# A change to a kernel

A Trainium2 kernel in raw Bass. Each change is traced through the code before it is run; then its result is given, and at the end why.

## The inputs

From the reference program:

~~~python
D_MODEL = 1024
BATCH = 1
SEQ = 512
DEPTH = 1
DEC_BATCH = 1
DEC_SEQ = 64
PAST_LEN = 1024
CHUNK = 64
Q_BLOCK = 128
FOX_HEADS = D_MODEL // 128
FOX_DH = 64
DIFF_HEADS = D_MODEL // 256
DIFF_DH = 64
FOX_W = FOX_HEADS * FOX_DH
DIFF_W = DIFF_HEADS * 2 * DIFF_DH
MIX_W = FOX_W + DIFF_W
IN_W = 3 * FOX_W + FOX_HEADS + 3 * DIFF_W
REL_BUCKETS = 32
REL_MAX_DIST = 128
PEER_HEADS = 8
PEER_KEYS = 128
PEER_EXPERTS = PEER_KEYS * PEER_KEYS
PEER_QDIM = 256
PEER_TOPK = 16
PEER_BLOCK = 128
LN_EPS = 1e-5
NEG_INF = -1e30
DEEP_ALPHA = (2 * DEPTH) ** 0.25
DEEP_BETA = (8 * DEPTH) ** -0.25
kernel_name = "hybrid_fox_diffattn_peer_stream_step"
_drawn_inputs = setup_inputs
def setup_inputs(seed: int = 0) -> dict:
    key = jax.random.key(seed)
    ks = jax.random.split(key, 32)
    f32 = jnp.float32
    nrm = lambda k, shape, s=1.0: jax.random.normal(k, shape, f32) * s
    col_scale = jnp.concatenate([
        jnp.ones((2 * FOX_W,), f32), jnp.full((FOX_W,), DEEP_BETA, f32),
        jnp.ones((FOX_HEADS + 2 * DIFF_W,), f32), jnp.full((DIFF_W,), DEEP_BETA, f32)])
    return {
        "x_prompt": nrm(ks[0], (BATCH, SEQ, D_MODEL)),
        "x_sample": nrm(ks[1], (DEC_BATCH, DEC_SEQ, D_MODEL)),
        "cache_fox_k": nrm(ks[2], (DEPTH, DEC_BATCH, PAST_LEN, FOX_HEADS, FOX_DH)),
        "cache_fox_v": nrm(ks[3], (DEPTH, DEC_BATCH, PAST_LEN, FOX_HEADS, FOX_DH), DEEP_BETA),
        "cache_fox_logf": jax.nn.log_sigmoid(jax.random.uniform(ks[4], (DEPTH, DEC_BATCH, PAST_LEN, FOX_HEADS), f32, 1.0, 5.0)),
        "cache_diff_k": nrm(ks[5], (DEPTH, DEC_BATCH, PAST_LEN, DIFF_HEADS, 2 * DIFF_DH)),
        "cache_diff_v": nrm(ks[6], (DEPTH, DEC_BATCH, PAST_LEN, DIFF_HEADS, 2 * DIFF_DH), DEEP_BETA),
        "w_in": nrm(ks[7], (DEPTH, D_MODEL, IN_W), D_MODEL ** -0.5) * col_scale,
        "b_f": jax.random.uniform(ks[8], (DEPTH, FOX_HEADS), f32, 1.0, 4.0),
        "lam_q1": nrm(ks[9], (DEPTH, DIFF_DH), 0.1),
        "lam_k1": nrm(ks[10], (DEPTH, DIFF_DH), 0.1),
        "lam_q2": nrm(ks[11], (DEPTH, DIFF_DH), 0.1),
        "lam_k2": nrm(ks[12], (DEPTH, DIFF_DH), 0.1),
        "subln_g": 1.0 + nrm(ks[13], (DEPTH, 2 * DIFF_DH), 0.02),
        "w_out": nrm(ks[14], (DEPTH, MIX_W, D_MODEL), MIX_W ** -0.5 * DEEP_BETA),
        "rel_bias": nrm(ks[15], (REL_BUCKETS, DIFF_HEADS), 0.5),
        "ln1_g": 1.0 + nrm(ks[16], (DEPTH, D_MODEL), 0.02),
        "ln1_b": nrm(ks[17], (DEPTH, D_MODEL), 0.02),
        "ln2_g": 1.0 + nrm(ks[18], (DEPTH, D_MODEL), 0.02),
        "ln2_b": nrm(ks[19], (DEPTH, D_MODEL), 0.02),
        "peer_wq": nrm(ks[20], (DEPTH, D_MODEL, PEER_HEADS * PEER_QDIM), D_MODEL ** -0.5),
        "peer_subkeys": nrm(ks[21], (DEPTH, PEER_HEADS, 2, PEER_KEYS, PEER_QDIM // 2), (PEER_QDIM // 2) ** -0.5),
        "peer_u": nrm(ks[22], (DEPTH, PEER_EXPERTS, D_MODEL), D_MODEL ** -0.5),
        "peer_v": nrm(ks[23], (DEPTH, PEER_EXPERTS, D_MODEL), DEEP_BETA),
    }
def setup_inputs(seed=0):
    import zlib
    import numpy as np
    out = dict(_drawn_inputs(seed))
    spreads = {}
    factors = {'cache_fox_logf': 12.473,
     'lam_q1': 3.017,
     'lam_k1': 4.803,
     'subln_g': 2.709,
     'ln2_g': 8.337,
     'ln2_b': 8.215,
     'cache_fox_k': 2.668}
    for name, (base, spread) in spreads.items():
        noise = np.random.default_rng([zlib.crc32(name.encode()), seed]).standard_normal(out[name].shape)
        drawn = base * np.exp(spread * noise) if base else spread * noise
        out[name] = __import__('jax').numpy.asarray(drawn.astype(out[name].dtype))
    for name, factor in factors.items():
        out[name] = (out[name] * factor).astype(out[name].dtype)
    return out
~~~

## The kernel

This version passes the check below. Parts that the changes do not touch are left out, as marked.

~~~python
from contextlib import ExitStack
import math
import numpy as np
import concourse.bass as bass
from concourse import mybir
ALU = mybir.AluOpType
ACT = mybir.ActivationFunctionType
AX = mybir.AxisListType
F32 = mybir.dt.float32
U32 = mybir.dt.uint32
P = 128
D = 1024
KT = D // P
SEQ, DEC, PAST = 512, 64, 1024
NBP = SEQ // P
NB = NBP + 1
FOX_HEADS, DH = 8, 64
GROUPS = 8
MATS = 2 * GROUPS
SKEYS = PAST + P
QSCALE = DH ** -0.5
MASKED = -1e30 / QSCALE
HEADS, NKEYS, TOPK = 8, 128, 16
HALVES = 2 * HEADS
CAND = TOPK * TOPK
SLOTS = HEADS * TOPK
NEG_MAX = -3.0e38
EPS = 1e-5
ALPHA = 2.0 ** 0.25
LAM_INIT = 0.8 - 0.6 * math.exp(-0.3 * 0)
BUCKETS, MAX_DIST = 32, 128
REACH = PAST + P
FLEN = REACH + SEQ
TPL = 2 * SEQ - P
PROMPT_PART = (REACH - (SEQ - P) - (P - 1), TPL + P - 1, P)
SAMPLE_PART = (P - (DEC - 1), PAST + DEC + DEC - 1, DEC)
SETUP_ROWS = 4
FCH = FLEN // SETUP_ROWS
SMP = NBP
LAST = NB - 1
WRING = 5
HELD = 4
X_STEPS, O_STEPS, W_STEPS = 13, 14, HEADS + 2
H_STEPS, O0_STEPS = 6, 9
def parts_of(p):
    return ((0, 1), (1, 3), (3, 8)) if p == 0 else ((0, 4), (4, 8)) if p == SMP else ((0, 8),)
def t_plan(p):
    plan, ends = [], {h1 - 1: n for n, (_, h1) in enumerate(parts_of(p))}
    rounds = [(r if r < HEADS else None, r - 1 if r else None) for r in range(HEADS + 1)]
    if p == 0:
        rounds = [(0, None), (None, 0), (1, None)] + rounds[2:]
    for r in rounds:
        plan += [("round", r, s) for s in range(4)]
        if r[1] in ends:
            plan += [("decode", ends[r[1]], s) for s in range(5)]
    return plan
def t0_marks():
    out = []
    for steps, lo, hi in ((4, -27.3, -27.0), (4, -26.9, -26.5), (5, -25.2, -24.8), (4, -24.5, -22.0), (4, -21.0, 2.0),
                          (4, 4.0, 7.0), (5, 7.0, 10.0), (25, 10.0, 38.0)):
        out += [lo + (k + 0.5) * (hi - lo) / steps for k in range(steps)]
    return out
PART_BASE = [sum(len(parts_of(q)) for q in range(p)) for p in range(NB + 1)]
def part_at(p, at):
    if p == SMP:
        return PART_BASE[NB]
    return PART_BASE[p] + 1 + next(n for n, (_, h1) in enumerate(parts_of(p)) if at < h1 * TOPK)
PART_STARTS = {(p, h0 * TOPK if p < SMP else 0) for p in range(NB) for h0, _ in parts_of(p)}
URING, VRING = 6, 6
U_MORE, V_MORE = ((368, 1), (438, 2)), ((360, 3), (430, 3))
D_MORE = ((432, 8),)
GRP = 4
MARKS = 16
DRING = 8
JSLOTS = NBP * SLOTS + DEC
U_LAG, H_LAG = 3, 2
D_LAG = U_LAG + H_LAG + GRP - 1
V_LAG = D_LAG + 3
V_AT = V_LAG - U_LAG
J_STEPS = JSLOTS + V_LAG
def part_of(k):
    return min(k // SLOTS, NBP)
def on_tensor(k):
    p = part_of(k)
    at = k - p * SLOTS
    if p == SMP:
        return True
    if at < 3:
        return False
    if 350 <= k < 380:
        return k % 2 == 0
    lo, hi = (52, 116) if p == SMP - 1 else (62, 122)
    return lo <= at < hi or k % 3 != 2
X_PSUM = 440
PE_COUNT = [0]
for _k in range(JSLOTS):
    PE_COUNT.append(PE_COUNT[-1] + on_tensor(_k))
def ring_plan(count, first, more):
    order, had, last, plan, n = list(range(first)), {}, {}, [], first
    more = dict(more)
    for k in range(count):
        if k in more:
            order = list(range(n, n + more[k])) + order
            n += more[k]
        b = order.pop(0)
        order.append(b)
        plan.append((b, last.get(b), had.get(b, 0)))
        last[b], had[b] = k, had.get(b, 0) + 1
    return plan
U_PLAN = ring_plan(JSLOTS, URING, U_MORE)
V_PLAN = ring_plan(JSLOTS, VRING, V_MORE)
D_PLAN = ring_plan(PE_COUNT[JSLOTS], DRING, [(PE_COUNT[k], n) for k, n in D_MORE])
U_BUFS, V_BUFS = (first + sum(n for _, n in more) for first, more in ((URING, U_MORE), (VRING, V_MORE)))
def nkeys(p):
    return PAST + DEC if p == SMP else (p + 1) * P
def rounds_of(p):
    t = -(-nkeys(p) // P)
    return [(c, min(4, t - c)) for c in range(0, t, 4)]
def mats(p):
    return GROUPS if p == SMP else MATS
def a_steps(p):
    return 3 * (GROUPS - 1) + 10 if p == SMP else MATS + 5
def a_end(p):
    return MATS * p + mats(p)
BAND = 32
BIAS_ROW = SEQ + P - 1
T_ROUNDS = [mats(p) * len(rounds_of(p)) for p in range(NB)]
BLOCK_1 = (1, 22), (22, 54), (54, 65), (65, 81), (70, 122)
BLOCKS = (-30, 6), (6, 46), (46, 60), (60, 78), (66, 121)
def mid_slots(p):
    x, a = (BLOCK_1 if p == 1 else BLOCKS)[0:2]
    return range((p - 1) * SLOTS + x[1], (p - 1) * SLOTS + a[1] - 4)
MID_OF = {k: p for p in range(1, SMP) for k in mid_slots(p)}
T_BASE = [sum(T_ROUNDS[:p]) for p in range(NB + 1)]
def spans():
    out = [("j", 0, J_STEPS, 0.0, float(J_STEPS))]
    for p in range(NB):
        if p == 0:
            x, a, o, w, t = (-100.0, -72.0), (-79.2, -45.0), (-45.0, -30.0), (-30.0, -20.0), (-27.3, 40.0)
            out.append(("h", 0, H_STEPS, -58.5, -46.0))
        elif p == SMP:
            x, a, o, w, t = (335.0, 361.0), (361.0, 403.0), (403.0, 417.0), (417.0, 433.0), (422.0, 488.0)
        else:
            x, a, o, w, t = ((p - 1) * SLOTS + np.array(BLOCK_1 if p == 1 else BLOCKS)).astype(float)
            out.append(("c", p, 1, x[1], x[1] + 1.0))
        out += [("x", p, X_STEPS) + tuple(x), ("a", p, a_steps(p)) + tuple(a), ("o", p, O_STEPS if p else O0_STEPS) + tuple(o),
                ("w", p, W_STEPS) + tuple(w), ("t", p, len(t_plan(p))) + tuple(t)]
        end = float(min((p + 1) * SLOTS, JSLOTS) + V_LAG)
        late = 4.0 if p == SMP - 1 else 0.0
        out.append(("f", p, 1, end + 1.0 + late, end + 2.0 + late))
        rows = 433.0 if p == SMP - 2 else end + 4.0 + late if p > SMP - 2 else (p + 1) * SLOTS + 78.0
        out.append(("n", p, 2, rows, rows + (3.0 if p in (1, SMP) else 10.0)))
    out.append(("c", 0, 2, 434.0, 446.0))
    return out
def weave(lanes):
    marks = []
    for name, p, steps, lo, hi in spans():
        marks += [(m, name, p) for m in (t0_marks() if (name, p) == ("t", 0) else
                                         [lo + (k + 0.5) * (hi - lo) / steps for k in range(steps)])]
    live = {}
    for _, name, p in sorted(marks):
        if name in lanes:
            if (name, p) not in live:
                live[name, p] = lanes[name](p)
            next(live[name, p])
    for lane in live.values():
        assert next(lane, None) is None
EARLY = 14
EARLY_AT = {("wo", 4): 6, ("wo", 5): 1, ("wo", 6): 1, ("wo", 7): 1, ("wq", 0): 1, ("wq", 1): 1, ("wq", 2): 1, ("wq", 3): 1, ("wq", 4): 1}
def x_tiles(p):
    return [("qk", i) for i in range(EARLY if p == 1 else 0, MATS)] + [("wv", i) for i in range(HELD, 8)]
def y_tiles(p):
    att = []
    if p == SMP:
        for g in range(GROUPS):
            att += [("ck", g), ("cv", g)]
    return att + [("wo", i) for i in range(KT)] + [("wq", i) for i in range(HALVES)]
STREAM = [(p,) + t for p in range(NB) for t in x_tiles(p) + y_tiles(p)]
WHERE = {t: n for n, t in enumerate(STREAM)}
def build(nc, a, o, scr):
    with ExitStack() as ctx:
        def sb(name, shape, dt=F32):
            return ctx.enter_context(nc.sbuf_tensor(name, shape, dt))
        def sem(name):
            return ctx.enter_context(nc.semaphore(name))
# ... lines 186 to 196 left out
        sub_k = sb("sub_k", [P, HALVES, NKEYS])
        x1 = [sb(f"x1_{n}", [P, D]) for n in range(3)]
        y_acc = [sb(f"y_acc{n}", [P, D]) for n in range(2)]
        stage = sb("stage", [P, 5 * SEQ])
# ... lines 201 to 206 left out
        mixT = stage[:, 3 * SEQ:3 * SEQ + D].rearrange("p (c q) -> p c q", q=P)
        mixT0 = x1[1][:, :].rearrange("p (c q) -> p c q", q=P)
        gt = stage[0:FOX_HEADS, 3 * SEQ:3 * SEQ + 6 * P].rearrange("p (c q) -> p c q", q=P)
        d_neg = sb("d_neg", [P, SKEYS])
# ... lines 211 to 213 left out
        NK = PAST + DEC
# ... lines 215 to 273 left out
        acc = ctx.enter_context(nc.psum_tensor("acc", [P, D], F32))
        mixer = ctx.enter_context(nc.psum_tensor("mixer", [P, 6 * 512], F32))
        ps_s, ps_o2, ps_t = mixer[:, 0:3 * 512], mixer[:, 3 * 512:5 * 512], mixer[:, 5 * 512:]
# ... lines 277 to 342 left out
        attn_read = sem("attn_read")
        ln_v = sem("ln_v")
        ln_r = sem("ln_r")
        x1_done = sem("x1_done")
        qh_done = sem("qh_done")
        qh_out = sem("qh_out")
        sc_done = sem("sc_done")
        sc_out = sem("sc_out")
        top_done = sem("top_done")
        gexp_done = sem("gexp_done")
        pick_done = sem("pick_done")
        idx_done = sem("idx_done")
        held_in = sem("held_in")
        u_in = [sem(f"u_in{n}") for n in range(U_BUFS)]
        v_in = [sem(f"v_in{n}") for n in range(V_BUFS)]
        u_used = sem("u_used")
        gelu_done = sem("gelu_done")
        coef_done = sem("coef_done")
        diag_done = sem("diag_done")
        vP_used = sem("vP_used")
        vD_used = sem("vD_used")
        acc_made = sem("acc_made")
        x_copied = sem("x_copied")
        x_placed = sem("x_placed")
        acc_read = sem("acc_read")
        ln2_row = sem("ln2_row")
        ln2_v = sem("ln2_v")
        ln2_r = sem("ln2_r")
        y_done = sem("y_done")
        out_k = sem("out_k")
        out_v = sem("out_v")
        out_lf = [sem(f"out_lf{n}") for n in range(2)]
        out_y = [sem(f"out_y{n}") for n in range(2)]
        dve_link = sem("dve_link")
        def wait(eng, semaphore, value):
            if value > 0:
                eng.wait_ge(semaphore, value)
        class Chain:
            def __init__(self, eng, semaphore):
                self.eng, self.sem, self.n = eng, semaphore, 0
            def link(self, ins):
                self.n += 1
                ins.then_inc(self.sem, 1)
                self.eng.wait_ge(self.sem, self.n)
        def slot(p, kind, i):
            return wring[:, WHERE[(p, kind, i)] % WRING, :]
        def landed(pe, p, kind, i):
            if p == 1 and kind == "qk" and i < EARLY:
                pe.wait_ge(early_in[i], 16)
                return early[i]
            n = WHERE[(p, kind, i)]
            pe.wait_ge(w_in[n % WRING], 16 * (n // WRING + 1))
            return wring[:, n % WRING, :]
        def on_scalar(m):
            return m < FOX_HEADS or m % 2 == 0
        def head_out(eng, p, m):
            if p == SMP:
                eng.wait_ge(oA_out, 12 * SMP + m + 1)
            elif on_scalar(m):
                eng.wait_ge(oA_out, 12 * p + (m + 1 if m < FOX_HEADS else FOX_HEADS + (m - FOX_HEADS) // 2 + 1))
            else:
                eng.wait_ge(oD_out, 4 * p + (m - FOX_HEADS) // 2 + 1)
        def row_added(eng, k):
            if on_tensor(k):
                eng.wait_ge(vP_used, PE_COUNT[k + 1])
            else:
                eng.wait_ge(vD_used, k + 1 - PE_COUNT[k + 1])
        def keys_gone(eng):
            eng.wait_ge(o_done, MATS * SMP)
            eng.wait_ge(out_k, 16 * SMP)
            eng.wait_ge(out_v, 16 * SMP)
# ... lines 414 to 428 left out
        def x_sync(sp, p):
            wait(sp, wo_done, KT * p)
            sp.dma_start(xT[:, :, :].rearrange("p c q -> p (c q)"), a["xT"][p * P:(p + 1) * P, :]).then_inc(xT_in, 16)
            if p == SMP:
# ... lines 433 to 448 left out
        def sample_bias(sp, h):
            if h >= 2:
                sp.wait_ge(max_done, MATS * SMP + FOX_HEADS // 2 + h - 1)
            _, n_, copies = SAMPLE_PART
            src = bass.AP(scr["srows"].tensor, h * copies * (n_ + 1) + copies - 1, [[n_, DEC], [1, PAST + DEC]])
            for r in (0, DEC):
                sp.dma_start(bias_s[1 + h % 2][r:r + DEC, 0:PAST + DEC], src).then_inc(sbias_in[h % 2], 16)
# ... lines 456 to 492 left out
        def y_store(sp, p):
            frames = DEC if p == SMP else P
            sp.wait_ge(y_done, p + 1)
            sp.dma_start(o["y"][p * P:p * P + frames, :], y_acc[p % 2][0:frames, :]).then_inc(out_y[p % 2], 16)
        def norm_row(pe, row, banks):
            for hf, bank in enumerate(banks):
                last = pe.matmul(bank, ident[64:96, 64 + row:65 + row].broadcast_to([32, P]),
                                 d_neg[64:96, hf * 512:(hf + 1) * 512], start=True, stop=True)
            return last
        def wide_row(pe, row, hf, bank):
            return pe.matmul(bank, ident[:, 64 + row:65 + row].broadcast_to([P, P]), d_neg[:, hf * 512:(hf + 1) * 512],
                             start=True, stop=True)
        def keep_warm(pe, n):
            for _ in range(n):
                pe.matmul(ps_t[:, :], ident[:, :], d_neg[:, 0:512], start=True, stop=True)
        def bias_rows(pe, rows):
            pe.wait_ge(s_rel, 32)
            for c in rows:
                wait(pe, s_rowc, c - 1)
                pe.matmul(ps_s[0:4, c % 2 * 512:c % 2 * 512 + FCH], relb, onehot_r[:, c * FCH:(c + 1) * FCH], start=True, stop=True)\
                    .then_inc(s_row, 1)
        def x_tensor(pe, p):
            frames = DEC if p == SMP else P
            pe.wait_ge(xT_in, 16 * (p + 1))
            wait(pe, qh_out, HEADS * p)
            wait(pe, t_out, T_BASE[p])
            wait(pe, y_done, p - 2)
            for t in range(MATS):
                if t == (1 if p == 0 else 0):
# ... lines 522 to 541 left out
                w = (held[:, j, :] if j < HELD else landed(pe, p, "wv", j)).rearrange("p (c n) -> p c n", n=512)
                hf = j // 4
                if j % 4 == 0:
                    pe.wait_ge(k_out, 2 * p + hf + 1)
                for c in range(2):
                    k = 2 * (j % 4) + c
                    last = pe.matmul(ps_o[0:frames, hf, :], xT[:, k, 0:frames], w[:, c, :], start=k == 0, stop=k == KT - 1)
                last.then_inc(v_done, 1)
                if j % 2:
                    yield
            yield
        def turned(p, n):
            return ps_o[:, 0, :] if p == SMP and n % 2 else ps_t[:, :]
        def head_sums(p, m, width):
            return ps_o[:, 1 if p else m % 2, 0:width]
        def ready(pe, p):
            pe.wait_ge(q_out, 4 * (p + 1))
            pe.wait_ge(k_out, 2 * (p + 1))
            pe.wait_ge(d_done, p + 1)
            if p == 0:
                pe.wait_ge(s_pad, 1)
                pe.wait_ge(s_made, 6)
                pe.wait_ge(ln_in, 16)
            wait(pe, sc_out, HEADS * p)
        def a_tensor(pe, p):
            nk, tb = nkeys(p), T_BASE[p]
            def scores(m):
                if not 0 <= m < MATS:
                    return
                g_, half, fox = m // 2, m % 2, m < FOX_HEADS
                if m == 0:
                    ready(pe, p)
                if m >= 2:
                    pe.wait_ge(max_done, MATS * p + m - 1)
                dst = ps_s[:, m % 2 * 512:m % 2 * 512 + nk]
                last = pe.matmul(dst, q_pad[:, g_, half, :], kT[:, g_, 0:nk], start=True, stop=not fox)
                if fox:
                    last = pe.matmul(dst, ident[:, m:m + 1].broadcast_to([P, P]), d_neg[:, 0:nk], start=False, stop=True)
                last.then_inc(s_done, 1)
            def transposes(m):
                if not 0 <= m < MATS:
                    return
                pe.wait_ge(exp_done, MATS * p + m + 1)
                wait(pe, t_out, tb + m)
                for j in range(nk // P):
                    last = pe.transpose(turned(p, m)[:, j * P:(j + 1) * P], logit_p[m % 3][:, j * P:(j + 1) * P], ident[:, :])
                last.then_inc(t_done, 1)
            def attend(m):
                if not 0 <= m < MATS:
                    return
                pe.wait_ge(t_out, tb + m + 1)
                if m == 0:
                    pe.wait_ge(v_out, 2 * (p + 1))
                if p and m:
                    head_out(pe, p, m - 1)
                elif m >= 2:
                    head_out(pe, p, m - 2)
                width = DH if m < FOX_HEADS else P
                col = m * DH if m < FOX_HEADS else m // 2 * P
                for c in range(nk // P):
                    last = pe.matmul(head_sums(p, m, width), pT2[m % 2][:, c, :], vS[:, c, col:col + width],
                                     start=c == 0, stop=c == nk // P - 1)
                last.then_inc(o_done, 1)
            for t in range(a_steps(p)):
                scores(t)
                transposes(t - 3)
                attend(t - 4)
                yield
        def sample_tensor(pe, p):
            nk, rounds, tb = nkeys(p), rounds_of(p), T_BASE[p]
            nr = len(rounds)
            def scores(g_):
                if not 0 <= g_ < GROUPS:
                    return
                fox = g_ < FOX_HEADS // 2
                if g_ == 0:
                    ready(pe, p)
                else:
                    pe.wait_ge(max_done, MATS * p + g_)
                landed(pe, p, "ck", g_)
                for c in range(0, nk, 512):
                    n = min(512, nk - c)
                    keys = slot(p, "ck", g_)[:, c:c + n] if c < PAST else kTs[:, g_, 0:n]
                    last = pe.matmul(ps_s[:, c:c + n], q_pair[:, g_, DEC:DEC + P], keys, start=True, stop=not fox)
                    if fox:
                        last = pe.matmul(ps_s[:, c:c + n], pairs[:, g_, :], d_neg[32:32 + FOX_HEADS, c:c + n], start=False, stop=True)
                last.then_inc(s_done, 1)
            def transposes(g_, r):
# ... lines 630 to 633 left out
                c0, n = rounds[r]
                wait(pe, t_out, tb + nr * g_ + r - 1)
                for j in range(n):
                    at = (c0 + j) * P
# ... lines 638 to 663 left out
        def h_tensor(pe, _):
            pe.wait_ge(oA_out, FOX_HEADS)
            for c in range(4):
                last = pe.transpose(ps_s[:, D + c * P:D + (c + 1) * P], x1[0][:, c * P:(c + 1) * P], ident[:, :])
            last.then_inc(mixF_done, 1)
            yield
            yield
            pe.wait_ge(mixF_out, 1)
            for c in range(4):
                wo_tile(pe, 0, c, mixT0, acc_p)
                yield
        def wo_tile(pe, p, c, mix, sums):
            w = landed(pe, p, "wo", c)
            for hf in range(2):
                last = pe.matmul(sums[hf], mix[:, c, :], w[:, hf * 512:(hf + 1) * 512], start=c == 0, stop=c == KT - 1)
            last.then_inc(wo_done, 1)
            if c == 0:
                for k in range(KT):
                    pe.matmul(sums[k // 4][:, k % 4 * P:(k % 4 + 1) * P], xT[:, k, :], ident_a[:, :], start=False, stop=False)
        def o0_tensor(pe):
# ... lines 684 to 698 left out
            for hf in range(2):
# ... lines 700 to 704 left out
                if hf == 0:
                    last.then_inc(wo_half, 1)
            wide_row(pe, 1, 1, ps_s[:, D:D + 512]).then_inc(ln1_row, 1)
            keep_warm(pe, 2)
            yield
# ... lines 710 to 722 left out
        def o_tensor(pe, p):
# ... lines 724 to 735 left out
            if p < SMP:
                pe.wait_ge(u_used, mid_slots(p).stop)
            pe.wait_ge(mixT_out, p + 1)
            for c in range(KT):
                wo_tile(pe, p, c, mixT, [ps_o[:, hf, :] for hf in range(2)])
                if c == 3:
                    yield
            norm_row(pe, 0, [ps_s[:, 0:512], ps_s[:, 512:D]]).then_inc(ln1_row, 1)
            for _ in range(4):
                yield
# ... lines 746 to 755 left out
        def w_tensor(pe, p):
            def key_scores(h):
                pe.wait_ge(qh_out, HEADS * p + h + 1)
                if h >= 2:
                    pe.wait_ge(sc_out, HEADS * p + h - 1)
                for j in range(2):
                    last = pe.matmul(ps_s[:, h % 2 * 512 + j * P:h % 2 * 512 + (j + 1) * P], qh[h % 2][:, j * P:(j + 1) * P],
                                     sub_k[:, 2 * h + j, :], start=True, stop=True)
                last.then_inc(sc_done, 1)
# ... lines 765 to 767 left out
            for t in range(W_STEPS):
                if t < HEADS:
                    if t >= 2:
                        pe.wait_ge(qh_out, HEADS * p + t - 1)
                    for j in range(2):
                        w = landed(pe, p, "wq", 2 * t + j).rearrange("p (c n) -> p c n", n=P)
# ... lines 774 to 780 left out
        def j_tensor(pe, _):
            for j in range(J_STEPS):
                v = j - V_LAG
                if v >= 0 and on_tensor(v):
# ... lines 785 to 788 left out
                    if first and p == SMP:
                        pe.wait_ge(y_done, SMP - 1)
                    elif first:
                        wait(pe, acc_read, p)
                    pe.wait_ge(diag_done, n + 1)
                    b, _, nth = V_PLAN[v]
# ... lines 795 to 800 left out
        def n_tensor(pe, p):
            pe.wait_ge(sc_out, HEADS * min(p + 3, NB))
            pe.wait_ge(t_out, T_BASE[min(p + 3, NB)])
            wait(pe, y_done, p)
            if p >= SMP - 1:
                pe.wait_ge(u_used, SMP * SLOTS)
                pe.wait_ge(acc_read, SMP)
                norm_row(pe, 2, [ps_o[:, hf, :] for hf in range(2)])
# ... lines 809 to 814 left out
        def x_scalar(act, p):
            frames = DEC if p == SMP else P
            for t in range(X_STEPS):
# ... lines 818 to 823 left out
                if t in (2, 4):
                    q = t // 2 - 1
                    act.wait_ge(qk_done, MATS * p + 4 * q + 4)
                    if q == 0:
                        wait(act, s_done, MATS * p)
                        if p == 0:
                            act.wait_ge(s_pad, 1)
# ... lines 831 to 835 left out
                if t in (10, 12):
# ... lines 837 to 840 left out
                    dst = vSs[0:DEC, hf * 512:(hf + 1) * 512] if p == SMP else vS[:, p, hf * 512:(hf + 1) * 512]
                    nc.scalar.copy(dst, ps_o[0:frames, hf, :]).then_inc(v_out, 1)
                yield
        def mixed_free(act, p):
            if p >= 3:
                act.wait_ge(u_used, (p - 2) * SLOTS)
                act.wait_ge(acc_made, p - 2)
        def a_scalar(act, p):
            nk, tb = nkeys(p), T_BASE[p]
            mixed = x1[p % 3]
            def exps(m):
                if not 0 <= m < MATS:
                    return
                act.wait_ge(max_done, MATS * p + m + 1)
                rows = logit_p[m % 3][:, 0:nk]
                nc.scalar.activation(rows, rows, ACT.Exp, scale=-1.0, bias=neg_max[:, m:m + 1], accum_out=row_sum[:, m:m + 1])\
                    .then_inc(exp_done, 1)
            def move_pT(m):
                if not 0 <= m < MATS:
                    return
                if m >= 2:
                    act.wait_ge(o_done, MATS * p + m - 1)
                act.wait_ge(t_done, tb + m + 1)
                nc.scalar.copy(pT2[m % 2][:, 0:nk // P, :], turned(p, m)[:, 0:nk].rearrange("p (c q) -> p c q", q=P)).then_inc(t_out, 1)
            def output(m):
                if not (0 <= m < MATS and on_scalar(m)):
                    return
                if m == 0:
                    mixed_free(act, p)
                width = DH if m < FOX_HEADS else P
                col = m * DH if m < FOX_HEADS else m // 2 * P
                act.wait_ge(inv_done, MATS * p + m + 1)
                act.wait_ge(o_done, MATS * p + m + 1)
                nc.scalar.activation(mixed[:, col:col + width], head_sums(p, m, width), ACT.Copy,
                                     scale=row_inv[:, m:m + 1]).then_inc(oA_out, 1)
# ... lines 876 to 884 left out
            def exps(g_):
                if not 0 <= g_ < GROUPS:
                    return
                act.wait_ge(max_done, MATS * p + g_ + 1)
                rows = logit_s[g_ % 2][:, 0:nk]
                nc.scalar.activation(rows, rows, ACT.Exp, scale=-1.0, bias=neg_max[:, g_:g_ + 1], accum_out=row_sum[:, g_:g_ + 1])\
                    .then_inc(exp_done, 1)
            def move_pT(g_, r):
                if not 0 <= g_ < GROUPS:
                    return
                c0, n = rounds[r]
                keys = min(P, nk - c0 * P)
                if g_ >= 2 and r == 0:
                    act.wait_ge(o_done, MATS * p + g_ - 1)
                act.wait_ge(t_done, tb + nr * g_ + r + 1)
                nc.scalar.copy(pT_s[g_ % 2][0:keys, c0:c0 + n, :],
                               turned(p, nr * g_ + r)[0:keys, 0:n * P].rearrange("p (c q) -> p c q", q=P)).then_inc(t_out, 1)
# ... lines 902 to 923 left out
        def h_scalar(act, _):
            for t in range(H_STEPS):
                if t == 1:
                    act.wait_ge(mixF_done, 1)
                    nc.scalar.copy(mixT0[:, 0:4, :], ps_s[:, D:D + 512].rearrange("p (c q) -> p c q", q=P)).then_inc(mixF_out, 1)
                yield
        def o0_scalar(act):
            for t in range(O0_STEPS):
# ... lines 932 to 934 left out
                if t == 2:
                    act.wait_ge(mixT_done, 1)
                    nc.scalar.copy(mixT0[:, 4:KT, :], ps_s[:, 0:512].rearrange("p (c q) -> p c q", q=P)).then_inc(mixT_out, 1)
                    act.wait_ge(ln1_row, 1)
                    for hf in range(2):
                        nc.scalar.copy(gain0[:, hf * 512:(hf + 1) * 512], ps_o[:, hf, :]).then_inc(gain_out, 1)
                if t == 4:
                    act.wait_ge(ln_v, 1)
# ... lines 943 to 952 left out
        def o_scalar(act, p):
            frames = DEC if p == SMP else P
            for t in range(O_STEPS):
# ... lines 956 to 969 left out
                if t == 13:
                    act.wait_ge(x1T_done, p + 1)
                    act.wait_ge(wo_done, KT * (p + 1))
                    nc.scalar.copy(mixT[:, :, :], ps_s[:, 0:D].rearrange("p (c q) -> p c q", q=P)).then_inc(x1T_out, 1)
                yield
        def w_scalar(act, p):
            for t in range(W_STEPS):
                h = t - 1
                if 0 <= h < HEADS:
                    act.wait_ge(qh_done, HALVES * p + 2 * h + 2)
                    if h >= 2:
                        act.wait_ge(sc_done, HEADS * p + h - 1)
                    nc.scalar.copy(qh[h % 2][:, 0:2 * P], ps_o[:, h % 2, 0:2 * P]).then_inc(qh_out, 1)
                h = t - 2
                if 0 <= h < HEADS:
                    act.wait_ge(sc_done, HEADS * p + h + 1)
                    if h == 0:
                        wait(act, pick_done, PART_BASE[p])
                    nc.scalar.copy(sc_flat[:, h * 2 * P:(h + 1) * 2 * P], ps_s[:, h % 2 * 512:h % 2 * 512 + 2 * P]).then_inc(sc_out, 1)
                yield
        def t_scalar(act, p):
            for kind, n, s in t_plan(p):
                if (kind, s) == ("decode", 0):
                    act.wait_ge(top_done, PART_BASE[p] + n + 1)
                    h0, h1 = parts_of(p)[n]
                    nc.scalar.activation(g_next[:, h0 * TOPK:h1 * TOPK], best_v[:, h0:h1, :].rearrange("p h k -> p (h k)"),
                                         ACT.Exp).then_inc(gexp_done, 1)
                yield
        def j_scalar(act, _):
            for j in range(J_STEPS):
                k = j - U_LAG - H_LAG
                if 0 <= k < JSLOTS and k % GRP == GRP - 1:
                    s = k - GRP + 1
                    p, c = part_of(k), s % MARKS
                    at = s - p * SLOTS
                    act.wait_ge(u_used, k + 1)
                    if s >= MARKS:
                        act.wait_ge(coef_done, (k - MARKS) // GRP + 1)
# ... lines 1008 to 1010 left out
                    if s >= MARKS:
                        wait(act, diag_done, PE_COUNT[k - MARKS + 1])
                        wait(act, vD_used, k - MARKS + 1 - PE_COUNT[k - MARKS + 1])
                    act.wait_ge(gelu_done, k // GRP + 1)
                    for i in range(GRP):
# ... lines 1016 to 1020 left out
                if 0 <= v < JSLOTS:
                    p = part_of(v)
                    if v == p * SLOTS:
                        act.wait_ge(x1_done, p + 1)
                        if p == 0:
                            act.wait_ge(qk_done, MATS + 2)
                        if p >= 2:
                            act.wait_ge(out_y[p % 2], 16 * (p // 2))
                        nc.scalar.mul(y_acc[p % 2][:, :], x1[p % 3][:, :], ALPHA).then_inc(acc_made, 1)
                    if on_tensor(v):
                        n = PE_COUNT[v]
                        b, before, _ = D_PLAN[n]
                        if before is not None:
                            act.wait_ge(vP_used, before + 1)
                        elif b >= DRING:
                            act.wait_ge(wo_done, KT * NB)
                        nc.scalar.activation(diags[b], (ident2 if p == SMP else ident)[:, :], ACT.Copy,
                                             scale=coef[:, v % MARKS:v % MARKS + 1]).then_inc(diag_done, 1)
                yield
        def f_scalar(act, p):
            act.wait_ge(ln2_v, p + 1)
            nc.scalar.activation(rstd2[:, p % 2, 0:1], mv2[:, p % 2, 1:2], ACT.Sqrt, bias=eps[:, 0:1]).then_inc(ln2_r, 1)
            yield
        def c_scalar(act, p):
            if p:
                act.wait_ge(x1_done, p)
                wait(act, y_done, p - 2)
                for hf in range(2):
                    last = nc.scalar.copy(x_mid[:, hf * 512:(hf + 1) * 512], x1[(p - 1) % 3][:, hf * 512:(hf + 1) * 512])
                last.then_inc(x_placed, 1)
                yield
                return
            act.wait_ge(qh_out, HEADS * NB)
            act.wait_ge(x1_done, NB)
            for hf in range(2):
                nc.scalar.copy(ps_o[:, hf, :], x1[(SMP - 1) % 3][:, hf * 512:(hf + 1) * 512]).then_inc(x_copied, 1)
            yield
            act.wait_ge(sc_out, HEADS * NB)
            act.wait_ge(y_done, SMP - 1)
            for hf in range(2):
                nc.scalar.copy(ps_s[:, hf * 512:(hf + 1) * 512], x1[SMP % 3][:, hf * 512:(hf + 1) * 512]).then_inc(x_copied, 1)
            yield
        def x_vector(dve, p, chain):
            link = chain.link
            z, na, e, u, l, t5 = (gt[:, i, :] for i in range(6))
            lf_row = logf[:, p % 2, :]
            for t in range(X_STEPS):
                if t == 1:
                    dve.wait_ge(gate_done, p + 1)
                    wait(dve, qh_done, HALVES * p)
                    if p >= 2:
                        dve.wait_ge(out_lf[p % 2], 16 * (p // 2))
                    if p == 0:
                        dve.wait_ge(s_const, 32)
                    link(nc.vector.tensor_scalar(z, ps_t[0:FOX_HEADS, 0:P], gbias[:, 0:1], None, ALU.add))
                    link(nc.vector.tensor_scalar(na, z, -1.0, None, ALU.mult))
# ... lines 1077 to 1092 left out
                if t == 9:
# ... lines 1094 to 1104 left out
                    else:
                        wait(dve, s_done, MATS * p)
                        link(nc.vector.tensor_tensor_scan(d_cum[:, :], lf_row, lf_row, carry[:, 0:1], ALU.add, ALU.bypass))
                        link(nc.vector.tensor_copy(carry[:, :], d_cum[:, P - 1:P]))
# ... lines 1109 to 1119 left out
        def a_vector(dve, p, chain):
            nk, tb, link = nkeys(p), T_BASE[p], chain.link
            mixed = x1[p % 3]
            def logits(m):
# ... lines 1124 to 1127 left out
                if m == 0:
                    wait(dve, sc_done, HEADS * p)
                    if p == 0:
                        dve.wait_ge(s_tmask, 2)
# ... lines 1132 to 1140 left out
            def inverse(m):
                if not 0 <= m < MATS:
                    return
                dve.wait_ge(exp_done, MATS * p + m + 1)
                last = nc.vector.reciprocal(row_inv[:, m:m + 1], row_sum[:, m:m + 1])
                if not on_scalar(m):
                    link(last)
                    last = nc.vector.tensor_scalar(row_inv[:, m:m + 1], row_inv[:, m:m + 1], lam_s[:, 5:6], None, ALU.mult)
                last.then_inc(inv_done, 1)
            def merge(m):
                if not 0 <= m < MATS or on_scalar(m):
                    return
                dst = mixed[:, m // 2 * P:(m // 2 + 1) * P]
                dve.wait_ge(inv_done, MATS * p + m + 1)
                dve.wait_ge(o_done, MATS * p + m + 1)
                head_out(dve, p, m - 1)
                nc.vector.scalar_tensor_tensor(dst, head_sums(p, m, P), row_inv[:, m:m + 1], dst, ALU.mult, ALU.add)\
                    .then_inc(oD_out, 1)
# ... lines 1159 to 1178 left out
            def inverse(g_):
                if not 0 <= g_ < GROUPS:
                    return
                dve.wait_ge(exp_done, MATS * p + g_ + 1)
                last = nc.vector.reciprocal(row_inv[:, g_:g_ + 1], row_sum[:, g_:g_ + 1])
                if g_ >= FOX_HEADS // 2:
                    link(last)
                    last = nc.vector.tensor_scalar(row_inv[DEC:P, g_:g_ + 1], row_inv[DEC:P, g_:g_ + 1], lam_s[DEC:P, 5:6], None, ALU.mult)
                last.then_inc(inv_done, 1)
# ... lines 1188 to 1271 left out
        def t_vector(dve, p, chain):
# ... lines 1273 to 1278 left out
            def last_eight(h):
                return nc.vector.max_index(best_i[:, h, 8:16], best_v[:, h, 8:16], cand2[:, :])
            def search(heads, s):
                r, h = heads
                halves = (2 * r, 2 * r + 1) if r is not None else ()
                if s == 0:
                    for n in halves:
                        dve.wait_ge(sc_out, HEADS * p + r + 1)
                        last = nc.vector.max(top_v[:, n, 0:8], sc[:, n, :])
                    if h is not None:
# ... lines 1289 to 1320 left out
                def same(half):
                    link(nc.vector.tensor_tensor(oh3, pick[:, half, cols].unsqueeze(2).broadcast_to([P, nh * TOPK, TOPK]),
                                                 iota16[:, :].unsqueeze(1).broadcast_to([P, nh * TOPK, TOPK]), ALU.is_equal))
                def number(half):
                    link(nc.vector.tensor_tensor(oh4, oh4, ti[:, h0:h1, half, :].unsqueeze(2).broadcast_to([P, nh, TOPK, TOPK]),
                                                 ALU.mult))
# ... lines 1327 to 1350 left out
                                            sum8[r, 1, h0:h1].unsqueeze(2).broadcast_to([r.stop - r.start, nh, TOPK]),
                                            ALU.mult).then_inc(pick_done, 1)
                    dve.wait_ge(pick_done, PART_BASE[p] + n + 1)
            for kind, n, s in t_plan(p):
                if kind == "round":
                    search(n, s)
                else:
                    decode(n, s)
                yield
        def j_vector(dve, _):
            for j in range(J_STEPS):
                k = j - U_LAG
                if 0 <= k < JSLOTS:
                    p = part_of(k)
                    if k == p * SLOTS:
                        dve.wait_ge(x1_done, p + 1)
                    if k % GRP == 0 and k >= MARKS:
                        dve.wait_ge(gelu_done, (k - MARKS) // GRP + 1)
                    b, _, nth = U_PLAN[k]
                    dve.wait_ge(u_in[b], 16 * (nth + 1))
                    u, x = u_buf[b], x1[p % 3][:, :]
                    if k in MID_OF:
                        dve.wait_ge(x_placed, MID_OF[k])
                        x = x_mid
                    if k >= X_PSUM:
                        dve.wait_ge(x_copied, 4 if p == SMP else 2)
                        x = ps_s[:, 0:D] if p == SMP else ps_o2
                    nc.vector.tensor_tensor_reduce(out=u, in0=u, in1=x, scale=1.0, scalar=0.0, op0=ALU.mult,
                                                   op1=ALU.add, accum_out=hid[:, k % MARKS:k % MARKS + 1]).then_inc(u_used, 1)
                v = j - V_LAG
                if v >= 0 and not on_tensor(v):
                    p, n = part_of(v), v - PE_COUNT[v]
                    dve.wait_ge(coef_done, v // GRP + 1)
                    if n == p * SLOTS - PE_COUNT[p * SLOTS]:
                        dve.wait_ge(acc_made, p + 1)
                    else:
                        dve.wait_ge(vD_used, n)
                    b, _, nth = V_PLAN[v]
                    dve.wait_ge(v_in[b], 16 * (nth + 1))
                    nc.vector.scalar_tensor_tensor(y_acc[p % 2][:, :], v_buf[b], coef[:, v % MARKS:v % MARKS + 1],
                                                   y_acc[p % 2][:, :], ALU.mult, ALU.add).then_inc(vD_used, 1)
                yield
        def f_vector(dve, p, chain):
            link, y, n = chain.link, y_acc[p % 2], p % 2
            end = min((p + 1) * SLOTS, JSLOTS)
            dve.wait_ge(vP_used, PE_COUNT[end])
            wait(dve, vD_used, end - PE_COUNT[end])
            if p == SMP:
                dve.wait_ge(acc_made, NB)
# ... lines 1400 to 1411 left out
        def n_vector(dve, p, chain):
            link, y, n = chain.link, y_acc[p % 2], p % 2
            dve.wait_ge(ln2_r, p + 1)
            link(nc.vector.reciprocal(rstd2[:, n, 1:2], rstd2[:, n, 0:1]))
            link(nc.vector.tensor_scalar(y[:, :], y[:, :], mv2[:, n, 0:1], rstd2[:, n, 1:2], ALU.subtract, ALU.mult))
            yield
            dve.wait_ge(ln2_row, p + 1)
            link(nc.vector.tensor_tensor(y[:, :], y[:, :], ps_o2 if p >= SMP - 1 else ps_s[:, 0:D], ALU.mult))
            bs = acc_p if p >= SMP - 1 else acc_s
            link(nc.vector.tensor_tensor(y[:, 0:512], y[:, 0:512], bs[0], ALU.add))
            nc.vector.tensor_tensor(y[:, 512:D], y[:, 512:D], bs[1], ALU.add).then_inc(y_done, 1)
            yield
        def gather(pool, table, k):
            p = part_of(k)
            at = k - p * SLOTS
            b, before, _ = (U_PLAN if table == "peer_u" else V_PLAN)[k]
            if table == "peer_u":
# ... lines 1429 to 1431 left out
                if before is not None:
                    pool.wait_ge(u_used, before + 1)
            else:
                buf, landed_, own = v_buf[b], v_in[b], b < VRING
# ... lines 1436 to 1439 left out
            if before is None and not own:
                if k < SMP * SLOTS - 100:
                    pool.wait_ge(v_done, 8 * NB)
                else:
# ... lines 1444 to 1466 left out
        def _(pool):
# ... lines 1468 to 1490 left out
            for n, r in enumerate((0, DEC)):
                wait(pool, s_smask, n)
                part = smask_tile[r:r + DEC, PAST:PAST + DEC]
                nc.gpsimd.affine_select(out=part, in_=part, compare_op=ALU.is_ge, fill=MASKED, base=0,
# ... lines 1495 to 1497 left out
            def copies(first, n, copies_, name, h, signal):
                dst = bass.AP(scr[name].tensor, h * copies_ * (n + 1), [[n + 1, copies_], [1, n]])
                src = bass.AP(scr["row"].tensor, h * FLEN + first, [[0, copies_], [1, n]])
                pool.dma_start(dst, src).then_inc(signal, 16)
# ... lines 1502 to 1523 left out
        def _(pe):
            weave({"x": lambda p: x_tensor(pe, p), "a": lambda p: sample_tensor(pe, p) if p == SMP else a_tensor(pe, p), "h": lambda p: h_tensor(pe, p), "o": lambda p: o_tensor(pe, p) if p else o0_tensor(pe), "w": lambda p: w_tensor(pe, p), "j": lambda p: j_tensor(pe, p),
                   "n": lambda p: n_tensor(pe, p)})
        @block.scalar
        def _(act):
            for c in range(SETUP_ROWS):
                act.wait_ge(s_row, c + 1)
                nc.scalar.mul(row_stage[:, c * FCH:(c + 1) * FCH], ps_s[0:4, c % 2 * 512:c % 2 * 512 + FCH], 1.0 / QSCALE)\
                    .then_inc(s_rowc, 1)
            act.wait_ge(s_lam, 1)
            act.wait_ge(s_made, 1)
            nc.scalar.activation(lam_s[:, 2:4], lam_s[:, 0:2], ACT.Exp).then_inc(s_lame, 1)
            weave({"x": lambda p: x_scalar(act, p), "a": lambda p: sample_scalar(act, p) if p == SMP else a_scalar(act, p), "h": lambda p: h_scalar(act, p), "o": lambda p: o_scalar(act, p) if p else o0_scalar(act), "w": lambda p: w_scalar(act, p), "t": lambda p: t_scalar(act, p),
                   "j": lambda p: j_scalar(act, p), "f": lambda p: f_scalar(act, p), "c": lambda p: c_scalar(act, p)})
# ... lines 1538 to 1553 left out
            def o_lane(p):
                if p == 0:
                    dve.wait_ge(s_subln, 16)
                    chain.link(nc.vector.tensor_scalar(subln[:, :], subln[:, :], 1.0 - LAM_INIT, None, ALU.mult))
                return o_vector(dve, p, chain) if p else o0_vector(dve, chain)
            weave({"x": lambda p: x_vector(dve, p, chain), "a": lambda p: sample_vector(dve, p, chain) if p == SMP else a_vector(dve, p, chain), "o": o_lane, "t": lambda p: t_vector(dve, p, chain),
                   "j": lambda p: j_vector(dve, p), "f": lambda p: f_vector(dve, p, chain), "n": lambda p: n_vector(dve, p, chain)})
def _bucket(rel):
    half, exact = BUCKETS // 2, BUCKETS // 4
    n = abs(rel)
    steps = sum(n ** (half - exact) >= exact ** (half - exact) * (MAX_DIST // exact) ** k for k in range(1, half - exact))
    return (half if rel > 0 else 0) + (n if n < exact else exact + steps)
def kernel(**inputs):
# ... lines 1567 to 1569 left out
    def blocks(v):
        s = v[1]
        return np.concatenate([v[0].reshape(NBP, P, D), np.concatenate([s, s])[None]])
    def tiled(w):
        k, n = w.shape
        return w.reshape(k // P, P, n // P, P).transpose(2, 1, 0, 3).reshape(n // P, P, -1)
# ... lines 1576 to 1604 left out
    ins = {k: nc.dram_tensor(f"in_{k}", v.shape, mybir.dt.from_np(v.dtype), kind="ExternalInput").ap()
           for k, v in arrays.items()}
    o = {k: nc.dram_tensor(f"out_{k}", s, F32, kind="ExternalOutput").ap() for k, s in outs.items()}
    scr = {k: nc.dram_tensor(f"scr_{k}", s, F32, kind="Internal").ap()
# ... lines 1609 to 1621 left out
~~~

## The check

Each version is built for the chip and then run in the instruction-level simulator with its race detector on. The run must end, and the outputs must be finite and agree with the reference within bounds. A version can fail by a data race, a semaphore race, a deadlock, NaN or inf, wrong values, a read of memory that it has not written, or a refusal by the build. The simulator fills memory that was never written with NaN and refuses most reads of bytes that still belong to an earlier tile.

## Change 1, to the kernel above

~~~diff
--- before.py
+++ after.py
@@ -131,6 +131,9 @@
     x, a = (BLOCK_1 if p == 1 else BLOCKS)[0:2]
     return range((p - 1) * SLOTS + x[1], (p - 1) * SLOTS + a[1] - 4)
 MID_OF = {k: p for p in range(1, SMP) for k in mid_slots(p)}
+def late_slots(p):
+    return range((p - 1) * SLOTS + 94, p * SLOTS if p < SMP - 1 else (p - 1) * SLOTS + 100)
+LATE_OF = {k: p for p in range(1, SMP) for k in late_slots(p)}
 T_BASE = [sum(T_ROUNDS[:p]) for p in range(NB + 1)]
 def spans():
     out = [("j", 0, J_STEPS, 0.0, float(J_STEPS))]
@@ -142,7 +145,7 @@
             x, a, o, w, t = (335.0, 361.0), (361.0, 403.0), (403.0, 417.0), (417.0, 433.0), (422.0, 488.0)
         else:
             x, a, o, w, t = ((p - 1) * SLOTS + np.array(BLOCK_1 if p == 1 else BLOCKS)).astype(float)
-            out.append(("c", p, 1, x[1], x[1] + 1.0))
+            out.append(("c", p, 2, x[1], 2 * ((p - 1) * SLOTS + 91) - x[1]))
         out += [("x", p, X_STEPS) + tuple(x), ("a", p, a_steps(p)) + tuple(a), ("o", p, O_STEPS if p else O0_STEPS) + tuple(o),
                 ("w", p, W_STEPS) + tuple(w), ("t", p, len(t_plan(p))) + tuple(t)]
         end = float(min((p + 1) * SLOTS, JSLOTS) + V_LAG)
@@ -364,6 +367,7 @@
         acc_made = sem("acc_made")
         x_copied = sem("x_copied")
         x_placed = sem("x_placed")
+        x_late = sem("x_late")
         acc_read = sem("acc_read")
         ln2_row = sem("ln2_row")
         ln2_v = sem("ln2_v")
@@ -563,6 +567,8 @@
                 pe.wait_ge(s_made, 6)
                 pe.wait_ge(ln_in, 16)
             wait(pe, sc_out, HEADS * p)
+            if p >= 2:
+                pe.wait_ge(u_used, late_slots(p - 1).stop)
         def a_tensor(pe, p):
             nk, tb = nkeys(p), T_BASE[p]
             def scores(m):
@@ -1048,6 +1054,12 @@
                 for hf in range(2):
                     last = nc.scalar.copy(x_mid[:, hf * 512:(hf + 1) * 512], x1[(p - 1) % 3][:, hf * 512:(hf + 1) * 512])
                 last.then_inc(x_placed, 1)
+                yield
+                act.wait_ge(sc_out, HEADS * (p + 1))
+                wait(act, y_done, p - 1)
+                for hf in range(2):
+                    last = nc.scalar.copy(ps_s[:, hf * 512:(hf + 1) * 512], x1[(p - 1) % 3][:, hf * 512:(hf + 1) * 512])
+                last.then_inc(x_late, 1)
                 yield
                 return
             act.wait_ge(qh_out, HEADS * NB)
@@ -1372,6 +1384,9 @@
                     if k in MID_OF:
                         dve.wait_ge(x_placed, MID_OF[k])
                         x = x_mid
+                    if k in LATE_OF:
+                        dve.wait_ge(x_late, LATE_OF[k])
+                        x = ps_s[:, 0:D]
                     if k >= X_PSUM:
                         dve.wait_ge(x_copied, 4 if p == SMP else 2)
                         x = ps_s[:, 0:D] if p == SMP else ps_o2
~~~

### Trace

1. The diff, hunk by hunk.
 - `late_slots(p)` and `LATE_OF` are new index tables over j slots: 94..127 of the previous block for p = 1, 2, and 94..99 of it for p = 3.
 - The `"c"` span for p = 1..3 goes from 1 step on `(x[1], x[1] + 1.0)` to 2 steps on `(x[1], 2 * ((p - 1) * SLOTS + 91) - x[1])`. It alters where ScalarE instructions stand in the stream.
 - `x_late` is a new semaphore.
 - `ready` gains a TensorE wait on `u_used` for p >= 2.
 - `c_scalar` gains a second step: waits on `sc_out` and `y_done`, then two copies from `x1[(p - 1) % 3]` into `ps_s[:, 0:D]` (mixer banks 0 and 1), and an increment of `x_late`.
 - `j_vector` reads `ps_s[:, 0:D]` as `in1` for slots in `LATE_OF`.

2. The tables. `SLOTS` = 8 * 16 = 128, `SMP` = 4, `JSLOTS` = 4 * 128 + 64 = 576. `late_slots(1)` = 94..127, `late_slots(2)` = 222..255, `late_slots(3)` = 350..355. `MID_OF` for p = 1 uses `BLOCK_1`: x = (1, 22), a = (22, 54), so slots 22..49. For p = 2 it uses `BLOCKS`: 128 + 6 = 134 up to 128 + 42 = 170, so 134..169. For p = 3 it is 262..297. No slot is in both tables, and all late slots lie below `X_PSUM` = 440. The tables are consistent.

3. Operands of the new read. `tensor_tensor_reduce` takes `u` from SBUF and `ps_s[:, 0:D]` from PSUM. That is one PSUM tensor input on VectorE, which the Trainium skill's PSUM page allows. The operand already appears in the `X_PSUM` path for the sample block. The ScalarE copies write fp32 to PSUM, also allowed, each half one 2 KiB bank. This closes.

4. Marks of the `"c"` span, by `weave`'s formula `lo + (k + 0.5) * (hi - lo) / steps`. Old form, p = 1: one mark at 22 + 0.5 = 22.5. New form, p = 1: lo = 22, hi = 2 * 91 - 22 = 160, hi - lo = 138. Mark 0 is 22 + 0.25 * 138 = 56.5. Mark 1 is 22 + 0.75 * 138 = 125.5. For p = 2: lo = 134, hi = 2 * 219 - 134 = 304, marks 176.5 and 261.5. For p = 3: lo = 262, hi = 2 * 347 - 262 = 432, marks 304.5 and 389.5. The value 91 is the middle of the whole span, not either mark. The generator performs the `x_mid` copies on its first `next` and the `ps_s` copies on its second, so the `x_mid` copy has moved from 22.5 to 56.5.

5. Does anything need the `x_mid` copy before mark 56.5? On VectorE, `j_vector` at j handles `k = j - U_LAG` = j - 3. At j = 25 (mark 25.5), k = 22 is the first slot in `MID_OF`, so `dve.wait_ge(x_placed, MID_OF[k])` waits for `x_placed` >= 1. The only printed increment is `last.then_inc(x_placed, 1)` in the first step of `c_scalar` with p >= 1. The earliest of these is p = 1 at mark 56.5 in the ScalarE stream. VectorE's queue is in order, so it halts here until ScalarE reaches that point.

6. Can ScalarE reach mark 56.5 while VectorE stands at slot 22? `j_scalar` takes `k = j - U_LAG - H_LAG` = j - 5 and, where `k % GRP == GRP - 1`, executes `act.wait_ge(u_used, k + 1)`. At j = 24, k = 19, it needs `u_used` >= 20: slots 0..19 come before the halt, so this is met. At j = 28 (mark 28.5), k = 23, it needs `u_used` >= 24. `u_used` rises by one per slot in `j_vector`, in its `.then_inc(u_used, 1)`. Slots 0..21 have run, so the value is 22. Slot 22 waits for `x_placed`. ScalarE therefore stops at mark 28.5, before the copy at 56.5 in its own in-order stream.
 The cycle is closed: VectorE slot 22 waits for the ScalarE copy, and the ScalarE wait ahead of that copy needs VectorE slots 22 and 23.

7. Could the lanes be woven in another order? `weave` sorts all marks in each engine's own lane set and advances each generator once per mark. The j lane has `J_STEPS` steps from 0 to `J_STEPS`, so its j-th mark is j + 0.5 exactly. 28.5 precedes 56.5 on ScalarE irrespective of the other lanes. In the passing code the copy at 22.5 precedes both 28.5 on ScalarE and the VectorE reader at 25.5, which shows how the old schedule avoided this cycle. The left-out lines in `j_scalar` follow the printed `u_used` wait and cannot move it.

8. The second copy. VectorE slot 94 is issued at j = 97 and waits for `x_late` >= 1, while its copy stands at mark 125.5. `j_scalar` at j = 100 has k = 95 and needs `u_used` >= 96, which needs slots 94 and 95. The same shape of cycle would occur there even if the first copy were in time.

9. The other new waits, briefly. `ready` for p = 2 waits for `u_used` >= 128 before `ps_s` is written again, which protects late readers of block 0. It runs where the block-2 attention span begins (mark 134 and later) in the TensorE stream, while slot 127 is at j = 130. The wait `sc_out` >= 16 for p = 1 comes from the w lane of block 1, marks 65..81, before 125.5. Whether left-out lines of `w_tensor`, `o_tensor` or `n_tensor` touch banks 0 and 1 in the late window cannot be told from the printed lines. The earlier failure makes this secondary.

10. Weighing. The cycle in steps 5 and 6 rests only on printed lines, and no schedule avoids it, because it runs between two in-order streams at fixed places. It is met at about slot 22 of the first block, before any `ps_s` late copy or read, so a race or wrong value from the new PSUM use is not reached. The forecast is that VectorE and ScalarE wait on each other for ever, and the run does not end.

Verdict before the run: it deadlocks (chance of passing: 3 in 100).

### Result

The version deadlocked.

~~~text
DeadlockException: Deadlock detected!
simulate(): machine quiescent with 19 timeline(s) still parked — deadlock:
  Core 0: DVE waits for ACT, ACT waits for DVE.
  Core 0: DVE is stuck at I-14292 (CustomDveAnt, kernel.py:1393): x_placed (Sem222) is 0 and must be >= 1. ACT I-10818 (TensorCopy, kernel.py:1055) would add 1, but comes 160 instructions after I-10586, where ACT is stuck; 2 more instructions would add to it.
  Core 0: ACT is stuck at I-10586 (Activation, kernel.py:862): max_done (Sem158) is 17 and must be >= 18. DVE I-18020 (ISA, kernel.py:
~~~

## Trying a fix

Steps 4 to 6 found this: the quarter marks put the `x_placed` copy after slot 22. ACT stops earlier than step 6 says, at block 1's `max_done` >= 18, behind that slot on DVE. Step 8's late copy needs its own mark before slot 94. The message is cut.

~~~diff
--- before.py
+++ after.py
@@ -146,5 +146,6 @@
         else:
             x, a, o, w, t = ((p - 1) * SLOTS + np.array(BLOCK_1 if p == 1 else BLOCKS)).astype(float)
-            out.append(("c", p, 2, x[1], 2 * ((p - 1) * SLOTS + 91) - x[1]))
+            out.append(("c", p, 1, x[1], x[1] + 1.0))
+            out.append(("c", p, 1, (p - 1) * SLOTS + 91.0, (p - 1) * SLOTS + 92.0))
         out += [("x", p, X_STEPS) + tuple(x), ("a", p, a_steps(p)) + tuple(a), ("o", p, O_STEPS if p else O0_STEPS) + tuple(o),
                 ("w", p, W_STEPS) + tuple(w), ("t", p, len(t_plan(p))) + tuple(t)]
~~~

`weave` keeps one generator per name and block, so two one-step spans still give two advances. The first copies return to 22.5, 134.5 and 262.5; the late ones stand at 91.5, 219.5 and 347.5, before their readers at 97.5, 225.5 and 353.5. Their `y_done` sources stand at 213.5 and 336.25, also earlier. The risk is a left-out write of banks 0 and 1 during block 2 to 4 projections; the printed waits make that unlikely. Chance of passing: 88 in 100.

The patched version passed the check.

The run confirms that the two spans remove the halt; the patched version was not run on a chip. The patch cures the fault, adds no order beyond what the change intended, and gives up no part of it: both copies remain. No run tested the late span alone, so its need rests on step 8. The line that raises `max_done` is left out, but the message's "ACT waits for DVE" places it behind the halted slot. The forecast's "unlikely" is a guess at left-out lines. The try's "needs its own mark before slot 94" is too strict: the patch's mark is enough, but to be in time the copy only has to precede, on ScalarE, every wait that can be met only after slot 94.

## Why change 1 failed

The deciding rule comes from the code, where `weave` fixes each engine's order by marks, and from the Trainium skill's strict FIFO for the ScalarE and VectorE queues: a producer must stand ahead of any wait that its consumer has to satisfy. The one-step span protected the first copy before the change. These are ordinary semaphore waits, and the skill's hang page lists unsatisfiable dependencies as a cause, so a chip would hang too (not run).

The trace in hindsight. The forecast was right, and steps 4 and 5 decided it. Step 6 is false in "ScalarE therefore stops at mark 28.5": ScalarE stopped earlier, in block 1's attention lane. The `u_used` wait named there would also have blocked, but was not reached. Step 9's doubt about left-out lines touching banks 0 and 1 is answered, for the simulator only, by the patched version's pass.

To carry over. When a generator lane gains a step, recompute every mark from the span's midpoint formula, and check that no wait woven ahead of a producer on its in-order engine, in any lane, can be met only after that producer's consumer has run. A producer's mark before its consumer's is a convenient choice, not the rule itself.
